# Sliding-window attention: unmasked second probability operand, value-difference operand and row sums taken from the matmul, with the related buffers, table and semaphores

A Trainium2 kernel in raw Bass, reviewed for correctness before it was run.

## The reference

~~~python
import jax
import jax.numpy as jnp
from jax import lax
import numpy as np
D_MODEL = 1024
BATCH = 1
SEQ = 512
DEPTH = 2
PLE_DIM = 256
HEAD_DIM = 64
CHUNK = 128
A_HEADS = 4
A_WIDTH = A_HEADS * HEAD_DIM
B_HEADS = 6
B_WIDTH = B_HEADS * HEAD_DIM
RET_THETA = 10000.0
C_HEADS = 6
C_KV_HEADS = 2
C_GROUP = C_HEADS // C_KV_HEADS
C_WIDTH = C_HEADS * HEAD_DIM
C_KV_WIDTH = C_KV_HEADS * HEAD_DIM
WINDOW = 128
ROPE_THETA = 500000.0
ROPE_DIM = HEAD_DIM // 4
MIX_WIDTH = A_WIDTH + B_WIDTH + C_WIDTH
IN_SIZES = (A_WIDTH, A_WIDTH, B_WIDTH, B_WIDTH, B_WIDTH, B_WIDTH, C_WIDTH, C_KV_WIDTH, C_KV_WIDTH)
IN_WIDTH = 2 * A_WIDTH + 4 * B_WIDTH + C_WIDTH + 2 * C_KV_WIDTH
D_FF = ((8 * D_MODEL + 3 * 256 - 1) // (3 * 256)) * 256
EPS = 1e-6
NEG_INF = -1e30
kernel_name = 'hymba_style_gmlp_retention_swa_hybrid'
def rms_norm(x, w):
    xf = x.astype(jnp.float32)
    y = xf * lax.rsqrt(jnp.mean(xf * xf, axis=-1, keepdims=True) + EPS)
    return (y * w.astype(jnp.float32)).astype(x.dtype)
def head_norm(x):
    xf = x.astype(jnp.float32)
    mu = jnp.mean(xf, axis=-1, keepdims=True)
    var = jnp.mean(jnp.square(xf - mu), axis=-1, keepdims=True)
    return (xf - mu) * lax.rsqrt(var + EPS)
def rope(x, rot_dim, theta):
    s = x.shape[1]
    half = rot_dim // 2
    inv = 1.0 / (theta ** (jnp.arange(half, dtype=jnp.float32) / half))
    ang = jnp.arange(s, dtype=jnp.float32)[:, None] * inv[None, :]
    cos = jnp.cos(ang)[None, :, None, :]
    sin = jnp.sin(ang)[None, :, None, :]
    xr = x[..., :rot_dim].astype(jnp.float32)
    x1, x2 = xr[..., :half], xr[..., half:]
    rot = jnp.concatenate([x1 * cos - x2 * sin, x2 * cos + x1 * sin], axis=-1).astype(x.dtype)
    return jnp.concatenate([rot, x[..., rot_dim:]], axis=-1)
def split_cols(t, sizes):
    out, start = [], 0
    for s in sizes:
        out.append(t[..., start:start + s])
        start += s
    return out
def gmlp_mixer(u, v, ln_w, ln_b, w_s, b_s):
    b, s, _ = u.shape
    nc = s // CHUNK
    u = jax.nn.gelu(u)
    v = jax.nn.gelu(v)
    vn = head_norm(v.reshape(b, s, A_HEADS, HEAD_DIM)).reshape(b, s, A_WIDTH)
    vn = (vn * ln_w.astype(jnp.float32) + ln_b.astype(jnp.float32)).astype(v.dtype)
    vc = vn.reshape(b, nc, CHUNK, A_HEADS, HEAD_DIM)
    causal = jnp.tril(jnp.ones((CHUNK, CHUNK), dtype=bool))
    ws = jnp.where(causal[None], w_s, 0.0)
    mixed = jnp.einsum('hts,bcshd->bcthd', ws, vc) + b_s.T[None, None, :, :, None]
    return u * mixed.reshape(b, s, A_WIDTH)
def retention_mixer(q, k, v, g, gn_w):
    b, s, _ = q.shape
    nc = s // CHUNK
    f32 = jnp.float32
    q = rope(q.reshape(b, s, B_HEADS, HEAD_DIM), HEAD_DIM, RET_THETA).astype(f32)
    k = rope(k.reshape(b, s, B_HEADS, HEAD_DIM), HEAD_DIM, RET_THETA).astype(f32) * (HEAD_DIM ** -0.5)
    v = v.reshape(b, s, B_HEADS, HEAD_DIM).astype(f32)
    gamma = 1.0 - 2.0 ** (-5.0 - jnp.arange(B_HEADS, dtype=f32))
    log_g = jnp.log(gamma)
    idx = jnp.arange(CHUNK, dtype=f32)
    diff = idx[:, None] - idx[None, :]
    d_intra = jnp.where(diff[None] >= 0,
                        jnp.exp(jnp.maximum(diff, 0.0)[None] * log_g[:, None, None]), 0.0)
    d_to_end = jnp.exp((CHUNK - 1 - idx)[:, None] * log_g[None, :])
    d_from_start = jnp.exp((idx + 1.0)[:, None] * log_g[None, :])
    d_chunk = jnp.exp(CHUNK * log_g)
    qc = q.reshape(b, nc, CHUNK, B_HEADS, HEAD_DIM)
    kc = k.reshape(b, nc, CHUNK, B_HEADS, HEAD_DIM)
    vc = v.reshape(b, nc, CHUNK, B_HEADS, HEAD_DIM)
    sc = jnp.einsum('bcthd,bcshd->bchts', qc, kc) * d_intra[None, None]
    o_intra = jnp.einsum('bchts,bcshe->bcthe', sc, vc)
    kv = jnp.einsum('bcshd,sh,bcshe->bchde', kc, d_to_end, vc)
    def step(state, kv_c):
        return state * d_chunk[None, :, None, None] + kv_c, state
    init = jnp.zeros((b, B_HEADS, HEAD_DIM, HEAD_DIM), f32)
    _, prev = lax.scan(step, init, jnp.moveaxis(kv, 1, 0))
    prev = jnp.moveaxis(prev, 0, 1)
    o_cross = jnp.einsum('bcthd,bchde->bcthe', qc, prev) * d_from_start[None, None, :, :, None]
    o = (o_intra + o_cross).reshape(b, s, B_HEADS, HEAD_DIM)
    o = head_norm(o).reshape(b, s, B_WIDTH) * gn_w.astype(f32)
    return (jax.nn.silu(g.astype(f32)) * o).astype(g.dtype)
def swa_sink_mixer(q, k, v, sinks):
    b, s, _ = q.shape
    nc = s // CHUNK
    q = rope(q.reshape(b, s, C_HEADS, HEAD_DIM), ROPE_DIM, ROPE_THETA)
    k = rope(k.reshape(b, s, C_KV_HEADS, HEAD_DIM), ROPE_DIM, ROPE_THETA)
    v = v.reshape(b, s, C_KV_HEADS, HEAD_DIM)
    qb = q.reshape(b, nc, CHUNK, C_KV_HEADS, C_GROUP, HEAD_DIM)
    def banded(t):
        tb = t.reshape(b, nc, CHUNK, C_KV_HEADS, HEAD_DIM)
        prev = jnp.pad(tb[:, :-1], ((0, 0), (1, 0), (0, 0), (0, 0), (0, 0)))
        return jnp.concatenate([prev, tb], axis=2)
    kb, vb = banded(k), banded(v)
    sc = jnp.einsum('bcqhgd,bckhd->bchgqk', qb, kb).astype(jnp.float32) * (HEAD_DIM ** -0.5)
    qpos = jnp.arange(CHUNK)[:, None] + CHUNK
    kpos = jnp.arange(2 * CHUNK)[None, :]
    rel = qpos - kpos
    in_window = (rel >= 0) & (rel < WINDOW)
    first_pad = (jnp.arange(nc)[:, None, None] == 0) & (kpos < CHUNK)[None]
    mask = in_window[None] & ~first_pad
    sc = jnp.where(mask[None, :, None, None], sc, NEG_INF)
    sink = jnp.broadcast_to(sinks.astype(jnp.float32).reshape(1, 1, C_KV_HEADS, C_GROUP, 1, 1),
                            sc.shape[:-1] + (1,))
    probs = jax.nn.softmax(jnp.concatenate([sc, sink], axis=-1), axis=-1)[..., :-1]
    o = jnp.einsum('bchgqk,bckhd->bcqhgd', probs.astype(vb.dtype), vb)
    return o.reshape(b, s, C_WIDTH)
def setup_inputs(seed: int = 0) -> dict:
    key = jax.random.key(seed)
    ks = jax.random.split(key, 19)
    f32 = jnp.float32
    def nrm(k, shape, scale):
        return jax.random.normal(k, shape, f32) * scale
    def gain(k, shape):
        return 1.0 + 0.1 * jax.random.normal(k, shape, f32)
    return {
        'x': nrm(ks[0], (BATCH, SEQ, D_MODEL), 1.0),
        'p': nrm(ks[1], (DEPTH, BATCH, SEQ, PLE_DIM), 1.0),
        'norm_mix_pre': gain(ks[2], (DEPTH, D_MODEL)),
        'w_in': nrm(ks[3], (DEPTH, D_MODEL, IN_WIDTH), D_MODEL ** -0.5),
        'gmlp_ln_w': gain(ks[4], (DEPTH, A_WIDTH)),
        'gmlp_ln_b': nrm(ks[5], (DEPTH, A_WIDTH), 0.02),
        'gmlp_ws': nrm(ks[6], (DEPTH, A_HEADS, CHUNK, CHUNK), CHUNK ** -0.5),
        'gmlp_bs': 1.0 + nrm(ks[7], (DEPTH, A_HEADS, CHUNK), 0.1),
        'ret_gn_w': gain(ks[8], (DEPTH, B_WIDTH)),
        'attn_sinks': nrm(ks[9], (DEPTH, C_HEADS), 0.5),
        'w_out': nrm(ks[10], (DEPTH, MIX_WIDTH, D_MODEL), MIX_WIDTH ** -0.5),
        'norm_mix_post': gain(ks[11], (DEPTH, D_MODEL)),
        'norm_ffn_pre': gain(ks[12], (DEPTH, D_MODEL)),
        'w_ffn_in': nrm(ks[13], (DEPTH, D_MODEL, 2 * D_FF), D_MODEL ** -0.5),
        'w_ffn_out': nrm(ks[14], (DEPTH, D_FF, D_MODEL), D_FF ** -0.5),
        'norm_ffn_post': gain(ks[15], (DEPTH, D_MODEL)),
        'w_ple_gate': nrm(ks[16], (DEPTH, D_MODEL, D_MODEL), D_MODEL ** -0.5),
        'w_ple_proj': nrm(ks[17], (DEPTH, PLE_DIM, D_MODEL), PLE_DIM ** -0.5),
        'ple_norm': gain(ks[18], (DEPTH, D_MODEL)),
    }
def reference(x, p, norm_mix_pre, w_in, gmlp_ln_w, gmlp_ln_b, gmlp_ws, gmlp_bs, ret_gn_w,
              attn_sinks, w_out, norm_mix_post, norm_ffn_pre, w_ffn_in, w_ffn_out,
              norm_ffn_post, w_ple_gate, w_ple_proj, ple_norm):
    for i in range(DEPTH):
        h = rms_norm(x, norm_mix_pre[i])
        proj = h @ w_in[i]
        a_u, a_v, b_q, b_k, b_v, b_g, c_q, c_k, c_v = split_cols(proj, IN_SIZES)
        y_a = gmlp_mixer(a_u, a_v, gmlp_ln_w[i], gmlp_ln_b[i], gmlp_ws[i], gmlp_bs[i])
        y_b = retention_mixer(b_q, b_k, b_v, b_g, ret_gn_w[i])
        y_c = swa_sink_mixer(c_q, c_k, c_v, attn_sinks[i])
        mix = jnp.concatenate([y_a, y_b, y_c], axis=-1) @ w_out[i]
        x = x + rms_norm(mix, norm_mix_post[i])
        h = rms_norm(x, norm_ffn_pre[i])
        gate, up = split_cols(h @ w_ffn_in[i], (D_FF, D_FF))
        f = (jax.nn.silu(gate) * up) @ w_ffn_out[i]
        x = x + rms_norm(f, norm_ffn_post[i])
        ple = rms_norm(p[i] @ w_ple_proj[i], ple_norm[i])
        x = x + jax.nn.sigmoid(x @ w_ple_gate[i]) * ple
    return x
_drawn_inputs = setup_inputs
def setup_inputs(seed=0):
    import zlib
    import numpy as np
    out = dict(_drawn_inputs(seed))
    spreads = {}
    factors = {'gmlp_ln_b': 6.022, 'attn_sinks': 3.251}
    for name, (base, spread) in spreads.items():
        noise = np.random.default_rng([zlib.crc32(name.encode()), seed]).standard_normal(out[name].shape)
        drawn = base * np.exp(spread * noise) if base else spread * noise
        out[name] = jnp.asarray(drawn.astype(out[name].dtype))
    for name, factor in factors.items():
        out[name] = (out[name] * factor).astype(out[name].dtype)
    return out
~~~

## The kernel before

This version passed the check below.

Parts that the change does not touch are left out, as marked.

~~~python
import numpy as np
import concourse.bass as bass
from concourse import mybir
F32 = mybir.dt.float32
F32R = mybir.dt.float32r
BF16 = mybir.dt.bfloat16
I32 = mybir.dt.int32
ALU = mybir.AluOpType
ACT = mybir.ActivationFunctionType
AX = mybir.AxisListType
P = 128
D = 1024
S = 512
TILES = S // P
KD = D // P
HD = 64
A_HEADS = 4
B_HEADS = 6
C_HEADS = 6
BW = B_HEADS * HD
AW = A_HEADS * HD
FF = 2816
FCH = FF // P
PLE = 256
EPS = 1e-6
NEG = -1e30
SLOTS = 3
RAWS = 3
PIECE = 1024
GROUPS = {
# ... lines 31 to 38 left out
GNAMES = list(GROUPS)
# ... lines 40 to 50 left out
STRIPS = plan_strips()
NS = len(STRIPS)
SIDX = {s: i for i, s in enumerate(STRIPS)}
# ... lines 54 to 202 left out
ACT_EVAC = ["ckv", "cq", "bv", "a", "bg"]
DVE_EVAC = ["bk", "bq"]
POSTS = ["mix", "ffn", "ple"]
TSTAGES = ["mix", "ffn", "gate"]
def small_tables():
    f = np.float32
    pos = np.arange(S, dtype=f)
    def angles(half, theta):
        inv = (1.0 / (f(theta) ** (np.arange(half, dtype=f) / f(half)))).astype(f)
        a = (pos[:, None] * inv[None, :]).astype(f).reshape(TILES, P, half).transpose(1, 0, 2)
        return np.cos(a).astype(f).reshape(P, -1), np.sin(a).astype(f).reshape(P, -1)
    rc, rs = angles(HD // 2, 10000.0)
    sc, ss = angles(HD // 8, 500000.0)
    i = np.arange(P)
    lower_t = (i[:, None] <= i[None, :]).astype(f)
    upper_t = (i[:, None] > i[None, :]).astype(f)
    later = (i[None, :] > i[:, None]).astype(np.int32)
    g = np.log(1.0 - 2.0 ** (-5.0 - np.arange(B_HEADS, dtype=np.float64)))
    qs = np.exp((i[:, None] + 1.0) * g[None, :])
    ks = np.exp(-(i[:, None] + 1.0) * g[None, :]) * HD ** -0.5
    gc = np.exp(P * g)
    gcol = np.stack([np.where(i < HD, gc[2 * j], gc[2 * j + 1]) for j in range(3)], 1)
    table = np.concatenate([np.eye(P), rc, rs, sc, ss, lower_t, upper_t, qs, ks, gcol], 1)
    return np.ascontiguousarray(table.astype(f)), later
TABLE_COLS = {}
_at = 0
for _n, _w in (("ident", P), ("rcos", 128), ("rsin", 128), ("scos", 32), ("ssin", 32), ("lowT", P),
               ("upT", P), ("qs", 6), ("ks", 6), ("gcol", 3)):
    TABLE_COLS[_n] = (_at, _at + _w)
    _at += _w
TABLE_W = _at
def build_trunk(nc, depth, x_in, p_t, pre_mix, w_in, ln_w, ln_b, ws_t, bs_t, gn_w, sinks, w_out,
                post_mix, pre_ffn, w_ffn_in, w_ffn_out, post_ffn, w_gate, w_ple, ple_norm,
                table, later, out):
    KB = 1024
    BASE = (nc.sbuf_base + 31) // 32 * 32
    def place(name, shape, dt, kb):
        return nc.alloc_sbuf_tensor_at(name, shape, dt, offset=BASE + int(kb * KB))
    x = place("x", [P, TILES, D], F32, 0)
    h_hi = place("h_hi", [P, KD, S], F32R, 16)
# ... lines 243 to 265 left out
    prob = [place(f"prob{i}", [P, C_HEADS, P], F32, (110, 48)[i]) for i in range(2)]
    ptl = [place(f"ptl{i}", [P, C_HEADS, P], F32, (113, 64)[i]) for i in range(2)]
    ptu = [place(f"ptu{i}", [P, C_HEADS, P], F32, (116, 54)[i]) for i in range(2)]
    swa_y = [place(f"swa_y{i}", [P, C_HEADS, HD], F32, (110, 48)[i]) for i in range(2)]
    cq = [place(f"cq{i}", [P, BW], F32, 113 + 1.5 * i) for i in range(2)]
    ck = place("ck", [P, TILES, P], F32, 116)
    rope_x = place("rope_x", [P, BW], F32, 119)
    rope_a = place("rope_a", [P, BW], F32, 120.5)
    rope_b = place("rope_b", [P, BW], F32, 122)
    ret_oc = bq
    ret_y = bk
    ret_sq = place("ret_sq", [P, BW], F32, 120.5)
    cT = place("cT", [P, 4, S], F32, 123.5)
    uv = place("uv", [P, TILES, 2 * AW], F32, 123.5)
    cv = place("cv", [P, TILES, P], F32, 131.5)
    wsT = place("wsT", [P, A_HEADS, P], F32, 133.5)
    vn = place("vn", [P, TILES, AW], F32, 110)
    vsq = place("vsq", [P, AW], F32, 115)
    state = place("state", [P, 3, P], F32, 196)
    upd = place("upd", [P, D], F32, 92)
    xn = [place(f"xn{i}", [P, D], F32, 96 + 4 * i) for i in range(2)]
    junk = place("junk", [P, D], BF16, 104)
    pre_w = place("pre_w", [P, D], F32, 106)
    ple_n = place("ple_n", [P, TILES, D], F32, 48)
    ple_w = place("ple_w", [P, D], F32, 64)
    p_raw = place("p_raw", [P, 2, S], F32, 68)
    p_hi = place("p_hi", [P, 2, S], F32R, 72)
    p_lo = place("p_lo", [P, 2, S], F32R, 76)
    sig = place("sig", [P, D], F32, 80)
    def T_(name):
        a, b = TABLE_COLS[name]
        return tab[:, a:b]
    tiny_at = [0]
    def small(n):
        a = tiny_at[0]
        tiny_at[0] += n
        return tiny[:, a:a + n]
    bs = small(A_HEADS)
    snk = small(C_HEADS)
    ss_post = [small(2) for _ in range(2)]
    r_post = [small(1) for _ in range(2)]
    ss_pre = [small(1) for _ in range(2)]
    t_pre = small(1)
    t_post = small(1)
    r_pre = [small(1) for _ in range(2)]
    r_mix = [small(1) for _ in range(TILES)]
    nsnk = small(C_HEADS)
    half_neg = small(6)
    neg_big = small(1)
    mx = [small(6) for _ in range(2)]
    negm = [small(6) for _ in range(2)]
    lsum = [small(6) for _ in range(2)]
    esink = [small(6) for _ in range(2)]
    rl = [small(6) for _ in range(2)]
    dsink = [small(6) for _ in range(2)]
    rmu = small(6)
    rvar = small(6)
    rr = [small(6) for _ in range(TILES)]
    rvt = small(6)
    gmu = small(4)
    gvar = small(4)
    gvt = small(4)
    gr = [small(4) for _ in range(2)]
    banks = [nc.alloc_psum_tensor(f"bank{i}", [P, 512], F32) for i in range(8)]
    sems = {}
    def sem(name):
        sems[name] = nc.alloc_semaphore(name)
# ... lines 333 to 358 left out
    xn_ready = sem("xn_ready")
    evac_act = sem("evac_act")
    evac_dve = sem("evac_dve")
    ck_roped = sem("ck_roped")
    cq_roped = sem("cq_roped")
    b_roped = sem("b_roped")
    gs_ready = sem("gs_ready")
    swa_T = sem("swa_T")
    swa_cT = sem("swa_cT")
    swa_cur = sem("swa_cur")
    swa_S = sem("swa_S")
    swa_prev = sem("swa_prev")
    swa_m = sem("swa_m")
    swa_exp = sem("swa_exp")
    swa_PT = sem("swa_PT")
    swa_PTm = sem("swa_PTm")
    swa_o = sem("swa_o")
    swa_yr = sem("swa_yr")
    ret_T = sem("ret_T")
    ret_kqT = sem("ret_kqT")
    ret_sc = sem("ret_sc")
    ret_scm = sem("ret_scm")
    ret_o = sem("ret_o")
    ret_kv = sem("ret_kv")
    ret_state = sem("ret_state")
    ret_oread = sem("ret_oread")
    ret_v = sem("ret_v")
    ret_r = sem("ret_r")
    ret_yr = sem("ret_yr")
# ... lines 388 to 437 left out
    def group_final(gname):
        n = 1 if GROUPS[gname][1] == 256 else 2
        return ("in", gname, n - 1)
    def evac(layer, gname, m):
        if gname in ACT_EVAC:
            return evac_act, layer * 4 * len(ACT_EVAC) + 4 * ACT_EVAC.index(gname) + m + 1
# ... lines 444 to 459 left out
    def in_parts(g, j):
# ... lines 461 to 467 left out
        return [(slice(k * width, (k + 1) * width), k0 + k) for k in range(kn)]
    def swa_bank(c, g):
        return banks[4 + 2 * (c % 2) + g]
    def ret_y_bank(c):
        return banks[7] if c < TILES - 1 else banks[5]
    with nc.Block() as block:
        @block.sync
        def _(sp):
            def load_x(m):
                sp.dma_start(x[:, m, :], x_in[m * P:(m + 1) * P, :]).then_inc(x_loaded[m], 16)
            sp.dma_start(tab[:, 0:P], table[:, 0:P]).then_inc(ident_loaded, 16)
            load_x(0)
            sp.dma_start(mix_col[:], pre_mix[0]).then_inc(mix_col_loaded, 16)
            for g in range(depth * NS):
# ... lines 482 to 506 left out
                for j, view in enumerate(pieces(g)):
# ... lines 508 to 514 left out
                    if q == 2:
                        load_x(2)
                        sp.dma_start(tab[:, P:TABLE_W], table[:, P:TABLE_W]).then_inc(table_loaded, 16)
                        load_x(3)
                        sp.dma_start(later_m[:], later).then_inc(consts_loaded, 16)
# ... lines 520 to 524 left out
        def _(pe):
# ... lines 526 to 531 left out
            def mm_in(layer, g, strip, m):
# ... lines 533 to 536 left out
                if i == 0:
                    gi = GNAMES.index(name)
                    if gi:
                        pe.wait_ge(*evac(layer, GNAMES[gi - 1], m))
                    else:
                        pe.wait_ge(h_lo_ready, t_count(layer, "mix", m))
# ... lines 543 to 569 left out
            def block_of(layer, strip, m):
# ... lines 571 to 576 left out
                elif kind == "out":
                    if i == 3:
                        if m < 2:
                            pe.wait_ge(*evac(layer, GNAMES[-1], 2 * m + 1))
                        if m == 2:
                            pe.wait_ge(y_lo_ready, y_count(layer, ("ret_yT", 3)))
# ... lines 583 to 611 left out
            def transposes(layer, stage, m):
# ... lines 613 to 623 left out
                for half in range(2):
# ... lines 625 to 628 left out
                    last.then_inc(x_T, 1)
            def rows(g):
                return slice(HD * g, HD * (g + 1))
            pe.wait_ge(ident_loaded, 16)
            for layer, e in schedule:
# ... lines 634 to 638 left out
                elif kind == "swa_T":
# ... lines 640 to 647 left out
                    pe.transpose(banks[4][:, 3 * P:4 * P], ck[:, c, :],
                                 T_("ident")).then_inc(swa_T, 1)
                elif kind in ("swa_cur", "swa_prev"):
                    c = e[1]
                    k0 = c if kind == "swa_cur" else c - 1
                    if k0 < 0:
                        continue
                    if kind == "swa_cur":
                        pe.wait_ge(swa_cT, layer * TILES + TILES)
                        if c >= 2:
# ... lines 658 to 660 left out
                    for j in range(3):
                        for g in range(2):
                            last = pe.matmul(swa_bank(c, g)[:, j * P:(j + 1) * P],
                                             cT[rows(g), j, ts(c)], cT[rows(g), 3, ts(k0)],
                                             start=True, stop=True, skip_group_check=True)
                    last.then_inc(swa_cur if kind == "swa_cur" else swa_prev, 1)
                elif kind == "swa_PT":
                    c = e[1]
                    pe.wait_ge(swa_exp, layer * TILES + c + 1)
                    for hh in range(C_HEADS):
                        last = pe.transpose(swa_bank(c, hh // 3)[:, (hh % 3) * P:(hh % 3 + 1) * P],
                                            prob[c % 2][:, hh, :], T_("ident"))
                    last.then_inc(swa_PT, 1)
                elif kind == "swa_o":
                    c = e[1]
                    pe.wait_ge(swa_PTm, layer * TILES + c + 1)
                    for hh in range(C_HEADS):
                        o = swa_bank(c, 0)[:, hh * HD:(hh + 1) * HD]
                        g = hh // 3
                        last = pe.matmul(o, ptl[c % 2][:, hh, :], cv[:, c, rows(g)], start=True, stop=(c == 0),
                                         skip_group_check=True)
                        if c:
                            last = pe.matmul(o, ptu[c % 2][:, hh, :], cv[:, c - 1, rows(g)], start=False,
                                             stop=True, skip_group_check=True)
                    last.then_inc(swa_o, 1)
                elif kind == "swa_yT":
                    c = e[1]
                    pe.wait_ge(swa_yr, layer * TILES + c + 1)
                    flat = swa_y[c % 2][:, :, :].rearrange("p h d -> p (h d)")
                    for k in range(3):
                        last = pe.transpose(swa_bank(c, 1)[:, k * P:(k + 1) * P], flat[:, k * P:(k + 1) * P],
                                            T_("ident"))
                    last.then_inc(y_T, 1)
                elif kind == "ret_T":
                    c = e[1]
                    pe.wait_ge(b_roped, layer * 2 * TILES + TILES + c + 1)
# ... lines 697 to 701 left out
                    for i, src in enumerate((bk, bq)):
                        for j in range(3):
                            last = pe.transpose(banks[4 + i][:, j * P:(j + 1) * P],
                                                src[:, c, j * P:(j + 1) * P], T_("ident"))
                    last.then_inc(ret_T, 1)
                elif kind == "ret_sc":
# ... lines 708 to 715 left out
                elif kind == "ret_o":
                    c = e[1]
                    pe.wait_ge(ret_scm, layer * TILES + c + 1)
                    if c == 0:
                        pe.wait_ge(evac_act, evac(layer, "bv", 3)[1])
                    else:
                        pe.wait_ge(ret_state, layer * 3 + c)
# ... lines 723 to 766 left out
        def _(act):
            def y_split(layer, e, bank, dst):
                n = y_count(layer, e)
                act.wait_ge(y_T, n)
                act.activation(dst, bank, ACT.Copy).then_inc(y_hi_ready, 1)
            def conv(g):
                if g >= depth * NS:
# ... lines 774 to 793 left out
            def pre(layer, stage, m):
# ... lines 795 to 805 left out
                act.activation(junk[:], x[:, m, :], ACT.Square, scale=D ** -0.5,
                               accum_out=ss_pre[n % 2]).then_inc(pre_sq, 1)
            def split_T(layer, stage, m):
                for half in range(2):
                    dst = h_hi[:, 4 * half:4 * half + 4, m * P:(m + 1) * P]
                    act.wait_ge(x_T, t_count(layer, stage, m, half))
                    src = banks[2 * m + half][:, :].rearrange("p (k t) -> p k t", k=4)
                    act.activation(dst, src, ACT.Copy).then_inc(h_hi_ready, 1)
            for layer, e in schedule:
                kind = e[0]
# ... lines 816 to 819 left out
                elif kind == "post":
# ... lines 821 to 829 left out
                    act.activation(junk[:, 0:512], banks[2 * m][:, :], ACT.Square, scale=D ** -0.5,
                                   accum_out=ss_post[n % 2][:, 0:1]).then_inc(post_sq, 1)
                    act.activation(junk[:, 512:D], banks[2 * m + 1][:, :], ACT.Square, scale=D ** -0.5,
                                   accum_out=ss_post[n % 2][:, 1:2]).then_inc(post_sq, 1)
                    if stage == "ffn" and m == 0:
                        act.wait_ge(p_loaded, 16 * (layer + 1))
                        act.activation(p_hi[:], p_raw[:], ACT.Copy).then_inc(p_hi_ready, 1)
                elif kind == "pre":
                    pre(layer, e[1], e[2])
# ... lines 839 to 845 left out
                elif kind == "mid":
# ... lines 847 to 854 left out
                    act.activation(mid_hi[:, j, :], banks[2 * (j % 4) + 1][:, :],
                                   ACT.Copy).then_inc(mid_hi_ready, 1)
                elif kind == "swa_T":
                    c = e[1]
                    act.wait_ge(swa_T, layer * TILES + c + 1)
                    act.activation(cT[:, :, c * P:(c + 1) * P],
                                   banks[4][:, :].rearrange("p (k t) -> p k t", k=4),
                                   ACT.Copy).then_inc(swa_cT, 1)
                elif kind == "swa_cur":
                    c = e[1]
                    act.wait_ge(swa_cur, layer * TILES + c + 1)
                    if c >= 2:
                        act.wait_ge(y_T, y_count(layer, ("swa_yT", c - 2)))
                    for g in range(2):
                        last = act.activation(prob[c % 2][:, 3 * g:3 * g + 3, :],
                                              swa_bank(c, g)[:, 0:BW].rearrange("p (h t) -> p h t", h=3),
                                              ACT.Copy)
                    last.then_inc(swa_S, 1)
                elif kind == "swa_prev":
                    c = e[1]
                    act.wait_ge(swa_m, layer * TILES + c + 1)
                    for hh in range(C_HEADS):
                        act.activation(prob[c % 2][:, hh, :], prob[c % 2][:, hh, :], ACT.Exp, scale=HD ** -0.5,
                                       bias=negm[c % 2][:, hh:hh + 1],
                                       accum_out=lsum[c % 2][:, hh:hh + 1])
                    act.activation(esink[c % 2], dsink[c % 2], ACT.Exp).then_inc(swa_exp, 1)
                elif kind == "swa_yT":
                    c = e[1]
                    y_split(layer, e, swa_bank(c, 1)[:, 0:BW].rearrange("p (k t) -> p k t", k=3),
                            y_hi[:, 5:8, c * P:(c + 1) * P])
                elif kind == "ret_T":
                    c = e[1]
                    act.wait_ge(ret_T, layer * TILES + c + 1)
                    for i in range(2):
                        last = act.activation(kqT[:, i, :, :],
                                              banks[4 + i][:, 0:BW].rearrange("p (k t) -> p k t", k=3),
                                              ACT.Copy)
                    last.then_inc(ret_kqT, 1)
                elif kind == "ret_yT":
# ... lines 894 to 896 left out
                elif kind == "gmlp_yT":
                    n = y_count(layer, e)
                    for k in range(2):
                        act.wait_ge(y_T, n - 1 + k)
                        act.activation(y_hi[:, k, :], banks[6 + k][:, :], ACT.Copy).then_inc(y_hi_ready, 1)
                elif kind == "mm" and e[1][0] == "in":
                    _, strip, m = e
                    name = strip[1]
                    if strip != group_final(name) or name not in ACT_EVAC:
                        continue
                    act.wait_ge(mm_done, mm_count(layer, strip, m))
                    if name == "ckv":
                        act.wait_ge(pre_r, pre_count(layer, "mix", m))
                        act.activation(ck[:, m, :], banks[m][:, 0:P], ACT.Copy, scale=r_mix[m])
                        act.activation(cv[:, m, :], banks[m][:, P:2 * P], ACT.Copy, scale=r_mix[m]).then_inc(evac_act, 1)
                    elif name == "cq":
                        if m >= 2:
                            act.wait_ge(swa_T, layer * TILES + m - 1)
                        act.activation(cq[m % 2][:].rearrange("p (j g d) -> p g j d", j=3, g=2),
                                       banks[m][:, 0:BW].rearrange("p (g j d) -> p g j d", j=3, g=2),
                                       ACT.Copy, scale=r_mix[m]).then_inc(evac_act, 1)
                    elif name == "bv":
                        act.activation(bv[:, m, :], banks[m][:, 0:BW], ACT.Copy, scale=r_mix[m]).then_inc(evac_act, 1)
                    elif name == "bg":
                        act.activation(bg[:, m, :], banks[m][:, 0:BW], ACT.Silu, scale=r_mix[m]).then_inc(evac_act, 1)
                    else:
                        if m == 0:
                            act.wait_ge(swa_prev, (layer + 1) * 3)
                        act.activation(uv[:, m, :], banks[m][:, :], ACT.Gelu_apprx_tanh,
                                       scale=r_mix[m]).then_inc(evac_act, 1)
        @block.gpsimd
        def _(pool):
            steps = [0]
            def step(ins):
                steps[0] += 1
                ins.then_inc(pool_step, 1)
                pool.wait_ge(pool_step, steps[0])
            pool.memset(half_neg, -0.5).then_inc(pool_init, 1)
            pool.memset(neg_big, NEG).then_inc(pool_init, 1)
            pool.wait_ge(pool_init, 2)
            def pre(layer, stage, m):
                n = pre_count(layer, stage, m)
                pool.wait_ge(pre_sq, n)
                if stage == "ffn" and xn_count(layer, m) > 2:
                    pool.wait_ge(xn_ready, xn_count(layer, m) - 2)
                if n > 1:
                    pool.wait_ge(pre_r, n - 1)
                step(pool.tensor_scalar(t_pre, ss_pre[n % 2], EPS, None, ALU.add))
                pool.tensor_tensor(r_mix[m] if stage == "mix" else r_pre[n % 2], t_pre, half_neg[:, 0:1],
                                   ALU.pow).then_inc(pre_r, 1)
            for layer, e in schedule:
                kind = e[0]
                if kind == "post":
                    n = post_count(layer, e[1], e[2])
                    pool.wait_ge(post_sq, 2 * n)
                    if n > 2:
                        pool.wait_ge(*post_used(n - 2))
                    if n > 1:
                        pool.wait_ge(post_r, n - 1)
                    step(pool.tensor_scalar(t_post, ss_post[n % 2][:, 0:1], ss_post[n % 2][:, 1:2], EPS,
                                            ALU.add, ALU.add))
                    pool.tensor_tensor(r_post[n % 2], t_post, half_neg[:, 0:1], ALU.pow).then_inc(post_r, 1)
                elif kind == "pre":
                    pre(layer, e[1], e[2])
                elif kind == "swa_cur" and e[1] == 0:
                    pool.wait_ge(ws_loaded, 16 * (layer + 1))
                    pool.affine_select(out=wsT[:], in_=wsT[:], compare_op=ALU.is_ge, fill=0.0, base=0,
                                       pattern=[[0, A_HEADS], [1, P]],
                                       channel_multiplier=-1).then_inc(ws_ready, 1)
                elif kind == "ret_o":
                    n = layer * TILES + e[1] + 1
                    pool.wait_ge(ret_v, n)
                    if n > 1:
                        pool.wait_ge(ret_r, n - 1)
                    step(pool.tensor_scalar(rvt, rvar, 1.0 / HD, EPS, ALU.mult, ALU.add))
                    pool.tensor_tensor(rr[e[1]], rvt, half_neg, ALU.pow).then_inc(ret_r, 1)
                elif kind == "gmlp_v":
                    n = layer * TILES + e[1] + 1
                    pool.wait_ge(gm_v, n)
                    if n > 2:
                        pool.wait_ge(gm_vn, n - 2)
                    if n > 1:
                        pool.wait_ge(gm_r, n - 1)
                    step(pool.tensor_scalar(gvt, gvar, 1.0 / HD, EPS, ALU.mult, ALU.add))
                    pool.tensor_tensor(gr[e[1] % 2], gvt, half_neg[:, 0:A_HEADS], ALU.pow).then_inc(gm_r, 1)
        @block.vector
        def _(dve):
            counts = {}
            def done(ins, signal):
                counts[signal.name] = counts.get(signal.name, 0) + 1
                ins.then_inc(signal, 1)
                return signal, counts[signal.name]
            def landed(token):
                if token:
                    dve.wait_ge(*token)
            def step(ins):
                landed(done(ins, dve_step))
            def heads(ap, n):
                return ap.rearrange("p (h d) -> p h d", h=n)
            def conv(g):
# ... lines 997 to 1021 left out
            def rope_full(layer, which, m):
# ... lines 1023 to 1034 left out
                cos = T_("rcos")[:, m * 32:(m + 1) * 32][:, None, None, :].to_broadcast([P, 6, 2, 32])
                sin = T_("rsin")[:, m * 32:(m + 1) * 32][:, None, None, :].to_broadcast([P, 6, 2, 32])
                dve.tensor_tensor(ar, xr, cos, ALU.mult)
                step(dve.tensor_tensor(br, xr, sin, ALU.mult))
                o = dst[:, m, :].rearrange("p (h s d) -> p h s d", h=6, s=2)
                dve.tensor_tensor(o[:, :, 0, :], ar[:, :, 0, :], br[:, :, 1, :], ALU.subtract)
                spent["rope"] = done(dve.tensor_tensor(o[:, :, 1, :], ar[:, :, 1, :], br[:, :, 0, :], ALU.add), b_roped)
            def rope_part(buf, n, m, signal):
                xr = heads(buf, n)[:, :, 0:16].rearrange("p h (s d) -> p h s d", s=2)
                ar = rope_a[:, 0:16 * n].rearrange("p (h s d) -> p h s d", h=n, s=2)
                br = rope_b[:, 0:16 * n].rearrange("p (h s d) -> p h s d", h=n, s=2)
                landed(spent.get("rope"))
                cos = T_("scos")[:, m * 8:(m + 1) * 8][:, None, None, :].to_broadcast([P, n, 2, 8])
                sin = T_("ssin")[:, m * 8:(m + 1) * 8][:, None, None, :].to_broadcast([P, n, 2, 8])
                dve.tensor_tensor(ar, xr, cos, ALU.mult)
                step(dve.tensor_tensor(br, xr, sin, ALU.mult))
                dve.tensor_tensor(xr[:, :, 0, :], ar[:, :, 0, :], br[:, :, 1, :], ALU.subtract)
                spent["rope"] = done(dve.tensor_tensor(xr[:, :, 1, :], ar[:, :, 1, :], br[:, :, 0, :], ALU.add), signal)
            def y_split(layer, e, bank, hi, lo):
                dve.wait_ge(y_hi_ready, y_count(layer, e))
                done(dve.tensor_tensor(lo, bank, hi.bitcast(F32), ALU.subtract), y_lo_ready)
            def mask3(ap):
                return ap[:, None, :].to_broadcast([P, 3, P])
            dve.wait_ge(pool_init, 2)
            spent = {}
            def split_T(layer, stage, m):
                for half in range(2):
                    src = banks[2 * m + half][:, :].rearrange("p (k t) -> p k t", k=4)
                    hi = h_hi[:, 4 * half:4 * half + 4, m * P:(m + 1) * P]
                    lo = h_lo[:, 4 * half:4 * half + 4, m * P:(m + 1) * P]
                    dve.wait_ge(h_hi_ready, t_count(layer, stage, m, half))
                    done(dve.tensor_tensor(lo, src, hi.bitcast(F32), ALU.subtract), h_lo_ready)
            for layer, e in schedule:
                kind = e[0]
                if kind == "conv":
                    conv(layer * NS + e[1])
# ... lines 1071 to 1115 left out
                elif kind == "swa_prev":
                    c = e[1]
                    dve.wait_ge(swa_S, layer * TILES + c + 1)
                    if c == 0:
                        dve.wait_ge(params_loaded, 16 * 5 * (layer + 1))
                        dve.wait_ge(consts_loaded, 16)
                        landed(spent.get("nsnk"))
                        spent["nsnk"] = done(dve.tensor_scalar(nsnk, snk, -1.0, None, ALU.mult), dve_step)
                    else:
                        dve.wait_ge(swa_prev, layer * 3 + c)
                    o = c % 2
                    for g in range(2):
                        old = (swa_bank(c, g)[:, 0:BW].rearrange("p (h t) -> p h t", h=3) if c
                               else neg_big[:, :, None].to_broadcast([P, 3, P]))
                        last = dve.copy_predicated(prob[o][:, 3 * g:3 * g + 3, :], mask3(later_m[:]), old)
                    step(last)
                    step(dve.tensor_reduce(mx[o], prob[o][:], AX.X, ALU.max))
                    step(dve.scalar_tensor_tensor(out=negm[o], in0=mx[o], scalar=-(HD ** -0.5), in1=nsnk,
                                                  op0=ALU.mult, op1=ALU.min))
                    done(dve.tensor_tensor(dsink[o], snk, negm[o], ALU.add), swa_m)
                elif kind == "swa_PT":
                    c = e[1]
                    dve.wait_ge(swa_PT, layer * TILES + c + 1)
                    for g in range(2):
                        b3 = swa_bank(c, g)[:, 0:BW].rearrange("p (h t) -> p h t", h=3)
                        h3 = slice(3 * g, 3 * g + 3)
                        last = dve.tensor_tensor(ptl[c % 2][:, h3, :], b3, mask3(T_("lowT")), ALU.mult)
                        if c:
                            last = dve.tensor_tensor(ptu[c % 2][:, h3, :], b3, mask3(T_("upT")), ALU.mult)
                    done(last, swa_PTm)
                elif kind == "swa_o":
                    c = e[1]
                    o = c % 2
                    dve.wait_ge(swa_exp, layer * TILES + c + 1)
                    step(dve.tensor_tensor(rl[o], lsum[o], esink[o], ALU.add))
                    inverse = done(dve.reciprocal(rl[o], rl[o]), dve_step)
                    dve.wait_ge(swa_o, layer * TILES + c + 1)
                    landed(inverse)
                    done(dve.tensor_tensor(swa_y[o][:], heads(swa_bank(c, 0)[:, 0:BW], 6),
                                           rl[o][:, :, None].to_broadcast([P, 6, HD]), ALU.mult), swa_yr)
                elif kind == "swa_yT":
                    c = e[1]
                    y_split(layer, e, swa_bank(c, 1)[:, 0:BW].rearrange("p (k t) -> p k t", k=3),
                            y_hi[:, 5:8, c * P:(c + 1) * P], y_lo[:, 5:8, c * P:(c + 1) * P])
                elif kind == "ret_sc":
                    c = e[1]
                    dve.wait_ge(ret_sc, layer * TILES + c + 1)
                    for g in range(2):
                        last = dve.tensor_tensor(scm[:, g, :, :],
                                                 banks[4 + g][:, 0:BW].rearrange("p (h t) -> p h t", h=3),
                                                 mask3(T_("lowT")), ALU.mult)
                    done(last, ret_scm)
                elif kind == "ret_o":
                    c = e[1]
                    if c == 0:
                        step(dve.memset(state[:], 0.0))
                    dve.wait_ge(ret_o, layer * TILES + c + 1)
                    o = heads(banks[4][:, 0:BW], 6)
                    step(dve.tensor_reduce(rmu, o, AX.X, ALU.add))
                    step(dve.tensor_scalar(rmu, rmu, 1.0 / HD, None, ALU.mult))
                    done(dve.tensor_tensor(heads(ret_oc[:, c, :], 6), o, rmu[:, :, None].to_broadcast([P, 6, HD]),
                                      ALU.subtract), ret_oread)
# ... lines 1178 to 1206 left out
                elif kind == "gmlp_v":
                    m = e[1]
                    dve.wait_ge(evac_act, evac(layer, "a", m)[1])
                    v = heads(uv[:, m, AW:2 * AW], A_HEADS)
                    step(dve.tensor_reduce(gmu, v, AX.X, ALU.add))
# ... lines 1212 to 1242 left out
                elif kind == "mm" and e[1][0] == "in":
# ... lines 1244 to 1247 left out
                    if name == "ckv":
                        dve.wait_ge(table_loaded, 16)
                        dve.wait_ge(evac_act, evac(layer, name, m)[1])
                        rope_part(ck[:, m, :], 2, m, ck_roped)
                    elif name == "cq":
                        dve.wait_ge(evac_act, evac(layer, name, m)[1])
                        rope_part(cq[m % 2][:], 6, m, cq_roped)
                    elif name in DVE_EVAC:
                        dve.wait_ge(mm_done, mm_count(layer, strip, m))
                        rope_full(layer, DVE_EVAC.index(name), m)
                    elif name == "bg":
                        dve.wait_ge(evac_act, evac(layer, name, m)[1])
                        if m == 0:
                            dve.wait_ge(params_loaded, 16 * 5 * (layer + 1))
                        done(dve.tensor_tensor(bg[:, m, :], bg[:, m, :], gnw[:], ALU.mult), gs_ready)
_ORDER = ["x_in", "p_t", "pre_mix", "w_in", "ln_w", "ln_b", "ws_t", "bs_t", "gn_w", "sinks", "w_out",
          "post_mix", "pre_ffn", "w_ffn_in", "w_ffn_out", "post_ffn", "w_gate", "w_ple", "ple_norm",
          "table", "later"]
def kernel(x, p, norm_mix_pre, w_in, gmlp_ln_w, gmlp_ln_b, gmlp_ws, gmlp_bs, ret_gn_w, attn_sinks,
           w_out, norm_mix_post, norm_ffn_pre, w_ffn_in, w_ffn_out, norm_ffn_post, w_ple_gate,
           w_ple_proj, ple_norm):
    import concourse.bacc as bacc
    from concourse.bass_utils import run_bass_kernel_spmd
    depth = w_in.shape[0]
    table, later = small_tables()
    values = {
        "x_in": np.asarray(x)[0],
        "p_t": np.asarray(p)[:, 0].transpose(0, 2, 1),
        "pre_mix": np.asarray(norm_mix_pre).reshape(depth, KD, P).transpose(0, 2, 1), "pre_ffn": norm_ffn_pre,
        "w_in": w_in, "ln_w": gmlp_ln_w, "ln_b": gmlp_ln_b,
        "ws_t": np.asarray(gmlp_ws).transpose(0, 3, 1, 2),
        "bs_t": np.asarray(gmlp_bs).transpose(0, 2, 1),
        "gn_w": ret_gn_w, "sinks": attn_sinks, "w_out": w_out, "post_mix": norm_mix_post,
        "w_ffn_in": w_ffn_in, "w_ffn_out": w_ffn_out, "post_ffn": norm_ffn_post,
        "w_gate": w_ple_gate, "w_ple": w_ple_proj, "ple_norm": ple_norm,
        "table": table, "later": later,
    }
    nc = bacc.Bacc("TRN2", target_bir_lowering=False, num_devices=1)
    arrays, args = {}, []
    for name in _ORDER:
        a = np.ascontiguousarray(values[name])
        arrays[f"in_{name}"] = a
        args.append(nc.dram_tensor(f"in_{name}", a.shape, mybir.dt.from_np(a.dtype), kind="ExternalInput").ap())
    out = nc.dram_tensor("out", [S, D], F32, kind="ExternalOutput").ap()
    build_trunk(nc, depth, *args, out)
    r = run_bass_kernel_spmd(nc, [arrays], core_ids=[0])
    return r.results[0]["out"].reshape(1, S, D)
~~~

## The change

The change lightens VectorE in the sliding-window branch. It writes the output as the full transposed probabilities times the previous chunk's values, plus the causal part times the difference of current and previous values, so the upper mask goes away and ScalarE can make the second operand with a plain copy. GpSimd prepares the value difference in `dv`. A column of ones in `cv` makes the same matmuls produce the softmax denominator, which replaces the six accumulator outputs of the exponentials.

~~~diff
--- before.py
+++ after.py
@@ -214,21 +214,20 @@
     rc, rs = angles(HD // 2, 10000.0)
     sc, ss = angles(HD // 8, 500000.0)
     i = np.arange(P)
     lower_t = (i[:, None] <= i[None, :]).astype(f)
-    upper_t = (i[:, None] > i[None, :]).astype(f)
     later = (i[None, :] > i[:, None]).astype(np.int32)
     g = np.log(1.0 - 2.0 ** (-5.0 - np.arange(B_HEADS, dtype=np.float64)))
     qs = np.exp((i[:, None] + 1.0) * g[None, :])
     ks = np.exp(-(i[:, None] + 1.0) * g[None, :]) * HD ** -0.5
     gc = np.exp(P * g)
     gcol = np.stack([np.where(i < HD, gc[2 * j], gc[2 * j + 1]) for j in range(3)], 1)
-    table = np.concatenate([np.eye(P), rc, rs, sc, ss, lower_t, upper_t, qs, ks, gcol], 1)
+    table = np.concatenate([np.eye(P), rc, rs, sc, ss, lower_t, qs, ks, gcol], 1)
     return np.ascontiguousarray(table.astype(f)), later
 TABLE_COLS = {}
 _at = 0
 for _n, _w in (("ident", P), ("rcos", 128), ("rsin", 128), ("scos", 32), ("ssin", 32), ("lowT", P),
-               ("upT", P), ("qs", 6), ("ks", 6), ("gcol", 3)):
+               ("qs", 6), ("ks", 6), ("gcol", 3)):
     TABLE_COLS[_n] = (_at, _at + _w)
     _at += _w
 TABLE_W = _at
 def build_trunk(nc, depth, x_in, p_t, pre_mix, w_in, ln_w, ln_b, ws_t, bs_t, gn_w, sinks, w_out,
@@ -276,9 +275,10 @@
     ret_y = bk
     ret_sq = place("ret_sq", [P, BW], F32, 120.5)
     cT = place("cT", [P, 4, S], F32, 123.5)
     uv = place("uv", [P, TILES, 2 * AW], F32, 123.5)
-    cv = place("cv", [P, TILES, P], F32, 131.5)
+    cv = place("cv", [P, TILES, 2, HD + 1], F32, 207.75)
+    dv = place("dv", [P, 2, 2, HD + 1], F32, 210)
     wsT = place("wsT", [P, A_HEADS, P], F32, 133.5)
     vn = place("vn", [P, TILES, AW], F32, 110)
     vsq = place("vsq", [P, AW], F32, 115)
     state = place("state", [P, 3, P], F32, 196)
@@ -313,9 +313,8 @@
     half_neg = small(6)
     neg_big = small(1)
     mx = [small(6) for _ in range(2)]
     negm = [small(6) for _ in range(2)]
-    lsum = [small(6) for _ in range(2)]
     esink = [small(6) for _ in range(2)]
     rl = [small(6) for _ in range(2)]
     dsink = [small(6) for _ in range(2)]
     rmu = small(6)
@@ -371,8 +370,12 @@
     swa_m = sem("swa_m")
     swa_exp = sem("swa_exp")
     swa_PT = sem("swa_PT")
     swa_PTm = sem("swa_PTm")
+    pt_masked0 = sem("pt_masked0")
+    pt_copied1 = sem("pt_copied1")
+    pt_copied0 = sem("pt_copied0")
+    dv_ready = sem("dv_ready")
     swa_o = sem("swa_o")
     swa_yr = sem("swa_yr")
     ret_T = sem("ret_T")
     ret_kqT = sem("ret_kqT")
@@ -673,16 +676,19 @@
                     last.then_inc(swa_PT, 1)
                 elif kind == "swa_o":
                     c = e[1]
                     pe.wait_ge(swa_PTm, layer * TILES + c + 1)
+                    if c:
+                        pe.wait_ge(pt_copied0, layer * (TILES - 1) + c)
+                        pe.wait_ge(dv_ready, layer * (TILES - 1) + c)
                     for hh in range(C_HEADS):
-                        o = swa_bank(c, 0)[:, hh * HD:(hh + 1) * HD]
+                        o = swa_bank(c, 0)[:, hh * (HD + 1):(hh + 1) * (HD + 1)]
                         g = hh // 3
-                        last = pe.matmul(o, ptl[c % 2][:, hh, :], cv[:, c, rows(g)], start=True, stop=(c == 0),
-                                         skip_group_check=True)
                         if c:
-                            last = pe.matmul(o, ptu[c % 2][:, hh, :], cv[:, c - 1, rows(g)], start=False,
-                                             stop=True, skip_group_check=True)
+                            pe.matmul(o, ptu[c % 2][:, hh, :], cv[:, c - 1, g, :], start=True, stop=False,
+                                      skip_group_check=True)
+                        last = pe.matmul(o, ptl[c % 2][:, hh, :], dv[:, c % 2, g, :] if c else cv[:, 0, g, :],
+                                         start=(c == 0), stop=True, skip_group_check=True)
                     last.then_inc(swa_o, 1)
                 elif kind == "swa_yT":
                     c = e[1]
                     pe.wait_ge(swa_yr, layer * TILES + c + 1)
@@ -874,11 +880,18 @@
                     c = e[1]
                     act.wait_ge(swa_m, layer * TILES + c + 1)
                     for hh in range(C_HEADS):
                         act.activation(prob[c % 2][:, hh, :], prob[c % 2][:, hh, :], ACT.Exp, scale=HD ** -0.5,
-                                       bias=negm[c % 2][:, hh:hh + 1],
-                                       accum_out=lsum[c % 2][:, hh:hh + 1])
+                                       bias=negm[c % 2][:, hh:hh + 1])
                     act.activation(esink[c % 2], dsink[c % 2], ACT.Exp).then_inc(swa_exp, 1)
+                elif kind == "swa_PT" and e[1]:
+                    c = e[1]
+                    act.wait_ge(swa_PT, layer * TILES + c + 1)
+                    act.activation(ptu[c % 2][:, 3:6, :], swa_bank(c, 1)[:, 0:BW].rearrange("p (h t) -> p h t", h=3),
+                                   ACT.Copy).then_inc(pt_copied1, 1)
+                    act.wait_ge(pt_masked0, layer * TILES + c + 1)
+                    act.activation(ptu[c % 2][:, 0:3, :], swa_bank(c, 0)[:, 0:BW].rearrange("p (h t) -> p h t", h=3),
+                                   ACT.Copy).then_inc(pt_copied0, 1)
                 elif kind == "swa_yT":
                     c = e[1]
                     y_split(layer, e, swa_bank(c, 1)[:, 0:BW].rearrange("p (k t) -> p k t", k=3),
                             y_hi[:, 5:8, c * P:(c + 1) * P])
@@ -907,9 +920,10 @@
                     act.wait_ge(mm_done, mm_count(layer, strip, m))
                     if name == "ckv":
                         act.wait_ge(pre_r, pre_count(layer, "mix", m))
                         act.activation(ck[:, m, :], banks[m][:, 0:P], ACT.Copy, scale=r_mix[m])
-                        act.activation(cv[:, m, :], banks[m][:, P:2 * P], ACT.Copy, scale=r_mix[m]).then_inc(evac_act, 1)
+                        act.activation(cv[:, m, :, 0:HD], banks[m][:, P:2 * P].rearrange("p (g d) -> p g d", g=2),
+                                       ACT.Copy, scale=r_mix[m]).then_inc(evac_act, 1)
                     elif name == "cq":
                         if m >= 2:
                             act.wait_ge(swa_T, layer * TILES + m - 1)
                         act.activation(cq[m % 2][:].rearrange("p (j g d) -> p g j d", j=3, g=2),
@@ -932,9 +946,10 @@
                 ins.then_inc(pool_step, 1)
                 pool.wait_ge(pool_step, steps[0])
             pool.memset(half_neg, -0.5).then_inc(pool_init, 1)
             pool.memset(neg_big, NEG).then_inc(pool_init, 1)
-            pool.wait_ge(pool_init, 2)
+            pool.memset(cv[:, :, :, HD:HD + 1], 1.0).then_inc(pool_init, 1)
+            pool.wait_ge(pool_init, 3)
             def pre(layer, stage, m):
                 n = pre_count(layer, stage, m)
                 pool.wait_ge(pre_sq, n)
                 if stage == "ffn" and xn_count(layer, m) > 2:
@@ -969,8 +984,15 @@
                     if n > 1:
                         pool.wait_ge(ret_r, n - 1)
                     step(pool.tensor_scalar(rvt, rvar, 1.0 / HD, EPS, ALU.mult, ALU.add))
                     pool.tensor_tensor(rr[e[1]], rvt, half_neg, ALU.pow).then_inc(ret_r, 1)
+                elif kind == "swa_cur":
+                    c = e[1]
+                    pool.wait_ge(evac_act, evac(layer, "ckv", c)[1])
+                    if c > 2:
+                        pool.wait_ge(swa_o, layer * TILES + c - 1)
+                    pool.tensor_tensor(dv[:, c % 2, :, :], cv[:, c, :, :], cv[:, c - 1, :, :],
+                                       ALU.subtract).then_inc(dv_ready, 1)
                 elif kind == "gmlp_v":
                     n = layer * TILES + e[1] + 1
                     pool.wait_ge(gm_v, n)
                     if n > 2:
@@ -1054,9 +1076,9 @@
                 dve.wait_ge(y_hi_ready, y_count(layer, e))
                 done(dve.tensor_tensor(lo, bank, hi.bitcast(F32), ALU.subtract), y_lo_ready)
             def mask3(ap):
                 return ap[:, None, :].to_broadcast([P, 3, P])
-            dve.wait_ge(pool_init, 2)
+            dve.wait_ge(pool_init, 3)
             spent = {}
             def split_T(layer, stage, m):
                 for half in range(2):
                     src = banks[2 * m + half][:, :].rearrange("p (k t) -> p k t", k=4)
@@ -1136,23 +1158,22 @@
                 elif kind == "swa_PT":
                     c = e[1]
                     dve.wait_ge(swa_PT, layer * TILES + c + 1)
                     for g in range(2):
+                        if g and c:
+                            dve.wait_ge(pt_copied1, layer * (TILES - 1) + c)
                         b3 = swa_bank(c, g)[:, 0:BW].rearrange("p (h t) -> p h t", h=3)
-                        h3 = slice(3 * g, 3 * g + 3)
-                        last = dve.tensor_tensor(ptl[c % 2][:, h3, :], b3, mask3(T_("lowT")), ALU.mult)
-                        if c:
-                            last = dve.tensor_tensor(ptu[c % 2][:, h3, :], b3, mask3(T_("upT")), ALU.mult)
-                    done(last, swa_PTm)
+                        done(dve.tensor_tensor(ptl[c % 2][:, 3 * g:3 * g + 3, :], b3, mask3(T_("lowT")), ALU.mult),
+                             (pt_masked0, swa_PTm)[g])
                 elif kind == "swa_o":
                     c = e[1]
                     o = c % 2
                     dve.wait_ge(swa_exp, layer * TILES + c + 1)
-                    step(dve.tensor_tensor(rl[o], lsum[o], esink[o], ALU.add))
-                    inverse = done(dve.reciprocal(rl[o], rl[o]), dve_step)
                     dve.wait_ge(swa_o, layer * TILES + c + 1)
-                    landed(inverse)
-                    done(dve.tensor_tensor(swa_y[o][:], heads(swa_bank(c, 0)[:, 0:BW], 6),
+                    both = swa_bank(c, 0)[:, 0:6 * (HD + 1)].rearrange("p (h e) -> p h e", h=6)
+                    step(dve.tensor_tensor(rl[o], both[:, :, HD], esink[o], ALU.add))
+                    step(dve.reciprocal(rl[o], rl[o]))
+                    done(dve.tensor_tensor(swa_y[o][:], both[:, :, 0:HD],
                                            rl[o][:, :, None].to_broadcast([P, 6, HD]), ALU.mult), swa_yr)
                 elif kind == "swa_yT":
                     c = e[1]
                     y_split(layer, e, swa_bank(c, 1)[:, 0:BW].rearrange("p (k t) -> p k t", k=3),
@@ -1281,9 +1302,9 @@
         "w_ffn_in": w_ffn_in, "w_ffn_out": w_ffn_out, "post_ffn": norm_ffn_post,
         "w_gate": w_ple_gate, "w_ple": w_ple_proj, "ple_norm": ple_norm,
         "table": table, "later": later,
     }
-    nc = bacc.Bacc("TRN2", target_bir_lowering=False, num_devices=1)
+    nc = bacc.Bacc("TRN2", target_bir_lowering=False, num_devices=1, dynamic_dma_scratch_size=1024)
     arrays, args = {}, []
     for name in _ORDER:
         a = np.ascontiguousarray(values[name])
         arrays[f"in_{name}"] = a
~~~

## The check

The check is the build for the chip, then a run in the instruction-level simulator with its race detector on. The run must end, and the outputs must be finite and agree with the reference within bounds. The ways it can end:

A. it passes
B. a data race: two accesses to the same memory (SBUF, PSUM or DRAM) that nothing orders, a PSUM bank conflict among them
C. a semaphore race: a wait that different increments can meet, or an increment or clear that is not ordered with a wait and can change what the wait sees
D. deadlock or hang: instructions wait on each other for ever, whether the build finds the cycle, the simulator stops, or the run times out
E. NaN or inf turns up in an output or on the way
F. wrong values: finite, but they differ from the reference by more than the check allows
G. a read of memory that was never written or still holds another tile's data, or an access out of bounds
H. the build refuses the kernel: no space, an operand or instruction that the hardware rules do not allow, or a check of the builder such as low-precision accumulation
I. the chip stops the program with an error

## The review, before the run

**Algebra.** `prob[q,k]` holds current scores for k ≤ q and previous-chunk scores for k > q. `lowT` keeps k ≤ q, so full·v_prev + low·(v_cur − v_prev) equals low·v_cur + up·v_prev. The ones column gives the full row sum from `ptu`, and `dv` column 64 is exactly 1 − 1 = 0. At c = 0 only `ptl` times `cv[:, 0, g, :]` runs. The upper entries there are exp of about −1e29, which is 0, so the sum is right. The cancellation costs only fp32 rounding.

**PSUM banks in swa_PT.** After `swa_PT`, ScalarE reads bank (c,1) while VectorE reads bank (c,0). ScalarE turns to bank 0 only after `pt_masked0`, and VectorE turns to bank 1 only after `pt_copied1`. Each engine does its first half before it waits, so there is neither a collision nor a cycle.

PE rewrites bank 0 only after `swa_PTm` and `pt_copied0`. `swa_yT` rewrites bank 1 after `swa_yr`, which follows both readers.

**Counts.**
- `pt_masked0` rises for c = 0..3, and its wait is `layer * TILES + c + 1`.
- `pt_copied1`, `pt_copied0` and `dv_ready` rise for c = 1..3, and their waits are `layer * (TILES - 1) + c`. In layer 1 these are 4, 5, 6, as needed.
- Each of these semaphores has one producing engine.

**dv slots.** c = 1, 2, 3 use slots 1, 0, 1. The rewrite at c = 3 waits `swa_o >= layer * TILES + 2`, which means chunk 1's matmuls are done. Across layers, the wait on the next layer's `ckv` evacuation follows the whole previous layer. The new `elif kind == "swa_cur"` comes after the branch for chunk 0, so it takes only c ≥ 1.

**cv.** ScalarE writes columns 0:64, and GpSimd writes column 64 once.
- GpSimd and VectorE both wait for `pool_init` at 3.
- PE inherits the memset through VectorE's `swa_PTm`.
- ScalarE's first `cv` write waits `pre_r`, which GpSimd raises after the memset.
- GpSimd's reads wait for `evac_act` of chunk c, which also covers c − 1.

**ptu now written by ScalarE.** `ptu[0]` aliases `ck`. Its only write, at c = 2, waits for a PE event that follows every `swa_T`. `ptu[1]` at c = 3 follows chunk 1's matmuls in PE order, through `swa_PT`. Slot 1 shares memory with late-layer buffers, and the dependency chain through x orders those.

**Matmul output.** 6 × 65 = 390 columns fit in 512. Each head opens with `start=True` and closes before the next head opens, so clearing the bank's written bits harms no open sum. This is the rule on the Trainium skill's PSUM page. VectorE reads only written columns, with one PSUM input per instruction. Odd offsets of 260 bytes are still 4-byte aligned.

**Reciprocal chain.** The sum, the reciprocal and the product are separated by `step`. `esink` is covered by `swa_exp`.

**Deadlock.** Every new wait points to the same or an earlier schedule event. PE's `swa_o` for c ≥ 1 now depends on GpSimd having passed its `ws_loaded` wait at chunk 0. That is safe if the load is issued early, as the parameter loads needed at `swa_prev` must be. The issuing lines are not shown.

**Space, the least trusted place.** `cv` takes 2080 bytes from 207.75 KiB and ends near 209.78. `dv` takes 1040 bytes from 210 KiB and ends near 211.02. The SBUF page gives about 208 KiB usable with a 16 KiB descriptor scratch, so this needs a smaller scratch, here `dynamic_dma_scratch_size=1024`. GpSimd issues no DMA in its block, so a small ring should do. The `tiny` slices sum to 173 floats before the change, 692 bytes, which would fit just below 207.75 KiB, but its placement is hidden. An overlap there, or a builder minimum for the scratch size, is the main remaining risk.

**Table.** Removing `upT` shrinks the array and `TABLE_COLS` together, and the shown uses through `T_` go by name.

Chances: A 81%, B 5%, C 1%, D 3%, E 1%, F 2%, G 1%, H 5%, I 1%.

Forecast: A.

## The result

The version passed the check. It also gave the right result on a Trainium2 chip.

## Which parts matter

Each of these was run through the same check:

- the change without its part at lines 973 to 1058 (from `elif kind == "gmlp_v":`) of the kernel before: deadlocked ("DeadlockException: Deadlock detected! / simulate(): machine quiescent with 47 timeline(s) still parked — deadlock: /   core 0 I-1131: parked on DeviceAcquire { device: Engine { engine: PE, component: WAIT_STAGE }, role: OTHER, parts: DeviceParts { mask: 65535, mode: 0 } }")

## Why

**The value difference.** GpSimd writes `dv` and PE reads it, ordered by `then_inc(dv_ready, 1)` and `pe.wait_ge(dv_ready, layer * (TILES - 1) + c)`. Chunks 1, 2 and 3 each raise it once, so the waits are 1, 2, 3 in layer 0 and 4, 5, 6 in layer 1.

The run with a part left out decides that the producer is needed. That part covers GpSimd's new `swa_cur` branch and VectorE's change from `dve.wait_ge(pool_init, 2)` to 3. A lower threshold is met no later than a higher one, so the second cannot cause a hang.

In code order the producer belongs to event `swa_cur` of a chunk, and the waiter is PE at `swa_o` of that chunk, which needs its scores. With the branch gone, no line raises `dv_ready`. PE then stops at the first such wait, chunk 1 of layer 0. This is a missing producer, not a cycle between two engines. The message fits ("engine: PE, component: WAIT_STAGE") but does not name the semaphore.

**Reuse of `dv`.** Chunk 3 writes slot 1 again. `pool.wait_ge(swa_o, layer * TILES + c - 1)` then asks for 2 in layer 0, so chunk 1's matmuls are over. No other wait in that branch orders the write after PE's reads; whether another GpSimd event would do so depends on the schedule that is left out. With `c + 1` in place of `c - 1`, GpSimd would wait for chunk 3's matmuls, which wait for this very write. Neither leaving the wait out nor `c + 1` was run.

**Two readers of the score banks.** ScalarE starts on bank (c,1) and VectorE on bank (c,0). They swap only through `act.wait_ge(pt_masked0, ...)` and `dve.wait_ge(pt_copied1, ...)`. Each raises its signal before it waits, so the handover cannot cycle. Without either wait, both could read one bank at once, a bank conflict (not run). For c ≥ 1 PE's output matmuls write bank (c,0) after `swa_PTm` and `pt_copied0`, and the latter also follows `pt_masked0`.

**Accumulation.** Six heads share one bank at columns 65·hh, 390 of 512 in all. For c ≥ 1 each head issues `start=True, stop=False` and then `start=(c == 0), stop=True` before the next head opens. A start clears written bits for the whole bank in the quadrants it writes. Issuing all six opening matmuls first would therefore clear the bits of open sums and lose the previous-chunk terms of all heads but the last (not run).

**The ones column.** It must survive both layers, since it is written only once, before `pool.wait_ge(pool_init, 3)`. ScalarE writes only `cv[:, m, :, 0:HD]`. The new `cv` has 2080 bytes. At its former 131.5 KiB it would have run 32 bytes into `wsT` at 133.5 KiB, so it could not stay there.

In `dv` the column is 1 − 1 = 0, so the denominator comes from the full row in `ptu`. At chunk 0 it comes from `ptl` and `cv`, which loses nothing because masked entries are exp of a huge negative number.

**Space.** `dv` ends near 211 KiB above the base. The build accepted this with `dynamic_dma_scratch_size=1024`. The default size was not run with these buffers.

**Not settled.** No run removed the handover waits, the reuse wait or the threshold of 3 by itself. The full schedule and the placement of `tiny` are left out, so part of the order is inferred from the data flow.

## On a chip

The version gave the right result on a Trainium2 chip, so no difference between simulator and chip showed for these inputs. For other edits of this code, the Trainium skill's page "PSUM — Partial Sum Buffer" says that one group clearing another's written bits gives wrong numbers with no error, so a run that merely ends on a chip would not vouch for the order of the matmuls.

## The review in hindsight

The forecast of A was right. The deciding steps were the counts, "`pt_copied1`, `pt_copied0` and `dv_ready` rise for c = 1..3, and their waits are `layer * (TILES - 1) + c`", and the handover, "Each engine does its first half before it waits". The first is the pair that the deadlocked run breaks: with GpSimd's branch out, the wait stays and the increments vanish.

One argument was weaker than it needed to be. For the reuse of `ptu[1]` the review said that chunk 3 "follows chunk 1's matmuls in PE order", which rests on a schedule that is left out above.

A shown line settles it, if the hidden `y_count` gives the count of `y_T` at that event. ScalarE's `act.wait_ge(y_T, y_count(layer, ("swa_yT", c - 2)))` at `swa_cur` of chunk 3 waits for the transpose of chunk 1. That transpose comes after `swa_yr`, and so after `swa_o` of chunk 1. ScalarE makes its copy into `ptu[1]` only after this.

The place named as least trusted, the space above 207.75 KiB, held: the build accepted it. Whether the scratch setting was the condition is not tested, since the default was not run with these buffers.

## What to carry to other kernels

When a change gives another engine the job of making a matmul operand, pair every new wait with its increment line and count both over all trips and layers. In the run without GpSimd's branch, the wait without its producer parked PE and stopped the machine. When several sums share one PSUM bank and quadrant and each opens with `start=True`, check that each is closed before the next one opens, since a start clears the written bits of the whole bank in its quadrants.
